# Gated delta-rule mixer with pooled branch, then convolved gated feed-forward layer

A Trainium2 kernel in Tile, and a series of changes to it. Each change is traced through the code, then its result is given.

The kernel runs one layer on 256 tokens of width 2048; each weight block listed in `srcs` is loaded on the sync queue, split into a high and a low F32R part, and handed out in list order by `weights()`. `gemm_b` and `gemm_a` accumulate three products per block in a two-slot `psm` PSUM pool and call `side()` once per 128-row step. In each of four head groups, `gdn` is a generator that `side()` advances by one `yield` at a time, so its masked Gram matrices, triangular inverse, DRAM round trips and output products are traced between the projection matmuls; `drain()` finishes it. `gdn` takes its PSUM from the four-slot `psg` pool and its SBUF from tags of the `mix` pool, which is closed before the feed-forward part. Dependencies follow the order in which the code traces accesses, and the framework adds the semaphores.

## The inputs

The reference program's inputs, by name, type and shape:

~~~text
x: float32 [1, 256, 2048]
norm_mix_w: float32 [1, 2048]
w_in: float32 [1, 2048, 14368]
conv_qkv_w: float32 [1, 4, 6144]
a_log: float32 [1, 16]
dt_bias: float32 [1, 16]
gdn_norm_w: float32 [1, 128]
pool_w: float32 [1, 4, 512, 512]
pool_scale: float32 [1, 2048]
w_out: float32 [1, 2048, 2048]
norm_ffn_w: float32 [1, 2048]
w_up: float32 [1, 2048, 11264]
conv_ffn_w: float32 [1, 3, 5632]
conv_ffn_b: float32 [1, 5632]
w_down: float32 [1, 5632, 2048]
norm_final_w: float32 [2048]
~~~

## The kernel

This version passes the check below.

~~~python
from contextlib import ExitStack
import concourse.bass as bass
import concourse.tile as tile
from concourse import bass_utils, mybir
from concourse._compat import with_exitstack
F32 = mybir.dt.float32
F32R = mybir.dt.float32r
I32 = mybir.dt.int32
AF = mybir.ActivationFunctionType
ALU = mybir.AluOpType
P = 128
S = 256
D = 2048
NH = 16
KD = D // P
DFF = 5632
KF = DFF // P
EPS = 1e-6
WINDOWS = (2, 4, 8, 16)
PAD = 16
C_Q, C_K, C_V, C_Z = 0, 2048, 4096, 6144
C_B, C_P, C_GA, C_GB = 8192, 8224, 10272, 12320
B0 = 32
NR = P // B0
AHEAD = 2
WAIT = 5
@with_exitstack
def kernel_body(
    ctx: ExitStack,
    tc: tile.TileContext,
    x: bass.AP,
    norm_mix_w: bass.AP,
    w_in: bass.AP,
    conv_qkv_w: bass.AP,
    a_log: bass.AP,
    dt_bias: bass.AP,
    gdn_norm_w: bass.AP,
    pool_w: bass.AP,
    pool_scale: bass.AP,
    w_out: bass.AP,
    norm_ffn_w: bass.AP,
    w_up: bass.AP,
    conv_ffn_w: bass.AP,
    conv_ffn_b: bass.AP,
    w_down: bass.AP,
    norm_final_w: bass.AP,
    out: bass.AP,
):
    nc = tc.nc
    mm = nc.tensor.matmul
    cpool = ctx.enter_context(tc.tile_pool(name="cpool", bufs=1))
    big = ctx.enter_context(tc.tile_pool(name="big", bufs=1))
    wpool = ctx.enter_context(tc.tile_pool(name="wpool", bufs=3))
    dpool = ctx.enter_context(tc.tile_pool(name="dram", bufs=2, space=bass.MemoryType.DRAM))
    psm = ctx.enter_context(tc.tile_pool(name="psm", bufs=2, space=bass.MemoryType.PSUM))
    psg = ctx.enter_context(tc.tile_pool(name="psg", bufs=4, space=bass.MemoryType.PSUM))
    cnt = [0]
    def nm(s):
        cnt[0] += 1
        return f"{s}_{cnt[0]}"
    def pg(shape=(P, 512)):
        return psg.tile(list(shape), F32, tag="g", name=nm("psg"))
    def cols(w, base, nk):
        return [w[c * 256 : (c + 1) * 256, base : base + 512].rearrange("(k p) f -> p k f", p=P)
                for c in range(nk // 2)]
    srcs = []
    for g in range(4):
        for base in (C_K, C_Q, C_V, C_P, C_GB):
            srcs += cols(w_in[0], base + 512 * g, KD)
            if g == 0 and base == C_K:
                srcs += [w_in[0, c * 1024 : (c + 1) * 1024, C_B : C_B + P].rearrange("(k p) f -> p k f", p=P)
                         for c in range(2)]
        srcs += cols(pool_w[0, g], 0, 4)
        for base in (C_Z, C_GA):
            srcs += cols(w_in[0], base + 512 * g, KD)
    for c in range(4):
        srcs += cols(w_out[0], 512 * c, KD)
    for c in range(DFF // 512):
        srcs += cols(w_up[0], 512 * c, KD) + cols(w_up[0], DFF + 512 * c, KD)
    for c in range(4):
        srcs += cols(w_down[0], 512 * c, KF)
    made = []
    taken = [0]
    def weights():
        begin(taken[0] + AHEAD + 1)
        taken[0] += 1
        return made[taken[0] - 1]
    def begin(n):
        while len(made) < min(len(srcs), n):
            src = srcs[len(made)]
            shape = list(src.shape)
            raw = wpool.tile(shape, F32, tag="raw", name=nm("raw"), bufs=4)
            nc.sync.dma_start(raw, src)
            hi = wpool.tile(shape, F32R, tag="whi", name=nm("whi"))
            nc.scalar.copy(hi, raw)
            lo = wpool.tile(shape, F32R, tag="wlo", name=nm("wlo"))
            nc.vector.tensor_tensor(lo, raw, hi.bitcast(F32), op=ALU.subtract)
            made.append((hi, lo))
    side_work = [iter(())]
    def side():
        next(side_work[0], None)
    def drain():
        for _ in side_work[0]:
            pass
    def gemm_b(rh, rl, nk):
        ps = psm.tile([P, 4, S], F32, tag="m", name=nm("psm"))
        for c in range(nk // 2):
            hi, lo = weights()
            for kk in range(2):
                k = 2 * c + kk
                for f in range(4):
                    w = hi[:, kk, f * P : (f + 1) * P]
                    mm(ps[:, f, :], w, rh(k), start=(k == 0 and f % 2 == 0), stop=False,
                       skip_group_check=True)
                    mm(ps[:, f, :], w, rl(k), start=False, stop=False, skip_group_check=True)
                for f in range(4):
                    mm(ps[:, f, :], lo[:, kk, f * P : (f + 1) * P], rh(k), start=False,
                       stop=(k == nk - 1), skip_group_check=True)
                side()
        return ps
    def gemm_a(lh, ll, nk):
        ps = psm.tile([P, 2, 512], F32, tag="m", name=nm("psm"))
        for c in range(nk // 2):
            hi, lo = weights()
            for kk in range(2):
                k = 2 * c + kk
                for t in range(2):
                    mm(ps[:, t, :], lh(k, t), hi[:, kk, :], start=(k == 0), stop=False)
                    mm(ps[:, t, :], ll(k, t), hi[:, kk, :], start=False, stop=False)
                    mm(ps[:, t, :], lh(k, t), lo[:, kk, :], start=False, stop=(k == nk - 1))
                side()
        return ps
    ones = cpool.tile([P, P], F32, name="ones")
    nc.gpsimd.memset(ones, 1.0)
    ident = cpool.tile([P, P], F32, name="ident")
    nc.gpsimd.affine_select(ident, ones, pattern=[[-1, P]], compare_op=ALU.is_equal, fill=0.0, base=0,
                            channel_multiplier=1)
    epsx = cpool.tile([P, 2], F32, name="epsx")
    nc.gpsimd.memset(epsx, -0.5)
    def mtile(i, shape, dt, name):
        return big.tile(shape, dt, tag=f"m{i}", name=name)
    mix = tc.tile_pool(name="mix", bufs=1)
    mp = mix.__enter__()
    nmrows = mp.tile([KD, P], F32, tag="w1", name="nmrows")
    nc.scalar.dma_start(nmrows, norm_mix_w[0].rearrange("(r p) -> r p", p=P))
    x0 = []
    for c in range(4):
        xc = mtile(c, [P, 2, 512], F32, f"x0_{c}")
        nc.sync.dma_start(xc, x[0, :, c * 512 : (c + 1) * 512].rearrange("(t p) d -> p t d", p=P))
        x0.append(xc)
        begin(c + 1)
    nmw = cpool.tile([P, KD], F32, name="nmw")
    pv = pg()
    nc.tensor.transpose(pv[:, :KD], nmrows, ident[:KD, :KD])
    nc.vector.tensor_copy(nmw, pv[:, :KD])
    xhi = big.tile([P, KD, S], F32R, tag="xhi", name="xhi")
    xlo = big.tile([P, KD, S], F32R, tag="xlo", name="xlo")
    for k2 in range(KD // 2):
        pt = pg([P, 2, S])
        for kk in range(2):
            k = 2 * k2 + kk
            for t in range(2):
                nc.tensor.transpose(pt[:, kk, t * P : (t + 1) * P], x0[k // 4][:, t, (k % 4) * P : (k % 4 + 1) * P],
                                    ident)
        for kk in range(2):
            k = 2 * k2 + kk
            nc.scalar.activation(xhi[:, k, :], pt[:, kk, :], AF.Copy, scale=nmw[:, k : k + 1])
            nc.vector.scalar_tensor_tensor(xlo[:, k, :], pt[:, kk, :], nmw[:, k : k + 1], xhi[:, k, :].bitcast(F32),
                                           op0=ALU.mult, op1=ALU.subtract)
    def xh(k):
        return xhi[:, k, :]
    def xl(k):
        return xlo[:, k, :]
    ps_k0 = gemm_b(xh, xl, KD)
    NV = 16 + 16 + 1 + KF
    V_PS, V_FFN, V_GDN, V_CB = 0, 16, 32, 33
    vrows = mp.tile([NV, P], F32, tag="th", name="vrows")
    for off, n, src in ((V_PS, 16, pool_scale), (V_FFN, 16, norm_ffn_w), (V_GDN, 1, gdn_norm_w), (V_CB, KF, conv_ffn_b)):
        nc.scalar.dma_start(vrows[off : off + n, :], src[0].rearrange("(r p) -> r p", p=P))
    cqrows = mp.tile([96, 2, P], F32, tag="cy", bufs=2, name="cqrows")
    nc.scalar.dma_start(cqrows, conv_qkv_w.rearrange("o j (r p) -> (o j r) p", p=P)
                        .rearrange("(a q) p -> q a p", a=2))
    cfrows = mp.tile([66, 2, P], F32, tag="cy", bufs=2, name="cfrows")
    nc.scalar.dma_start(cfrows, conv_ffn_w.rearrange("o j (r p) -> (o j r) p", p=P)
                        .rearrange("(a q) p -> q a p", a=2))
    alb = cpool.tile([P, NH], F32, name="alb")
    nc.scalar.dma_start(alb, a_log[0].partition_broadcast(P))
    dtb = cpool.tile([P, NH], F32, name="dtb")
    nc.scalar.dma_start(dtb, dt_bias[0].partition_broadcast(P))
    vec = cpool.tile([P, NV], F32, name="vec")
    pv = pg()
    nc.tensor.transpose(pv[:, :NV], vrows, ident[:NV, :NV])
    nc.vector.tensor_copy(vec, pv[:, :NV])
    cqw = cpool.tile([P, 192], F32, name="cqw")
    pv = pg()
    for a in range(2):
        nc.tensor.transpose(pv[:, a * 96 : (a + 1) * 96], cqrows[:, a, :], ident[:96, :96])
    nc.vector.tensor_scalar(cqw, pv[:, :192], 0.5, None, op0=ALU.mult)
    cfw = cpool.tile([P, 132], F32, name="cfw")
    pv = pg()
    for a in range(2):
        nc.tensor.transpose(pv[:, a * 66 : (a + 1) * 66], cfrows[:, a, :], ident[:66, :66])
    nc.vector.tensor_copy(cfw, pv[:, :132])
    psh = cpool.tile([P, 16], F32, name="psh")
    nc.vector.tensor_scalar(psh, vec[:, V_PS : V_PS + 16], 0.5, None, op0=ALU.mult)
    gw4 = cpool.tile([P, 1], F32, name="gw4")
    nc.vector.tensor_scalar(gw4, vec[:, V_GDN : V_GDN + 1], 0.25, None, op0=ALU.mult)
    def rstd_rows(ssq, dst):
        ms = cpool.tile([P, 2], F32, name=nm("ms"))
        nc.vector.tensor_scalar(ms, ssq, 1.0 / D, EPS, op0=ALU.mult, op1=ALU.add)
        rs = cpool.tile([P, 2], F32, name=nm("rs"))
        nc.gpsimd.tensor_tensor(rs, ms, epsx, op=ALU.pow)
        if dst is None:
            return rs
        pr = pg()
        for t in range(2):
            dg = cpool.tile([P, P], F32, tag="diag", bufs=2, name=nm("diag"))
            nc.vector.tensor_scalar(dg, ident, rs[:, t : t + 1], None, op0=ALU.mult)
            mm(pr[:, t * P : (t + 1) * P], ones, dg, start=True, stop=True)
        nc.vector.tensor_copy(dst, pr[:, :S])
        return rs
    ssq4 = cpool.tile([P, 2, 4], F32, tag="ssq4", name="ssq4a")
    for c in range(4):
        for t in range(2):
            junk = cpool.tile([P, 512], F32, tag="sqj", name=nm("junk"))
            nc.scalar.activation(junk, x0[c][:, t, :], AF.Square, accum_out=ssq4[:, t, c : c + 1])
    ssq = cpool.tile([P, 2], F32, name="ssq")
    nc.vector.tensor_reduce(ssq, ssq4, axis=mybir.AxisListType.X, op=ALU.add)
    rb1 = cpool.tile([P, S], F32, tag="rb", name="rb1")
    rstd_rows(ssq, rb1)
    rb4 = rb1.unsqueeze(1).to_broadcast([P, 4, S])
    tri1 = mp.tile([P, 2, P], F32, name="tri1")
    nc.gpsimd.affine_select(tri1[:, 0, :], ones, pattern=[[1, P]], compare_op=ALU.is_ge, fill=0.0, base=0,
                            channel_multiplier=-1)
    nc.gpsimd.tensor_copy(tri1[:, 1, :], ones)
    low = mp.tile([P, P], F32, name="low")
    nc.gpsimd.affine_select(low, ones, pattern=[[-1, P]], compare_op=ALU.is_gt, fill=0.0, base=0,
                            channel_multiplier=1)
    onesr = mp.tile([P, P], F32R, name="onesr")
    nc.vector.tensor_copy(onesr, ones)
    lowr = mp.tile([P, P], F32R, name="lowr")
    nc.vector.tensor_copy(lowr, low)
    def same_block(b, name, tag):
        e = mp.tile([P, P // b, b], F32, tag=tag, name=name)
        o3 = ones.rearrange("p (n b) -> p n b", b=b)
        nc.gpsimd.affine_select(e, o3, pattern=[[-b, P // b], [0, b]], compare_op=ALU.is_ge, fill=0.0,
                                base=0, channel_multiplier=1)
        nc.gpsimd.affine_select(e, e, pattern=[[b, P // b], [0, b]], compare_op=ALU.is_ge, fill=0.0,
                                base=b - 1, channel_multiplier=-1)
        return e
    eb = same_block(B0, "eb", "eb")
    idb = mp.tile([P, 8, B0], F32, name="idb")
    for cq in range(4):
        pr = slice(32 * cq, 32 * cq + 32)
        nc.gpsimd.affine_select(idb[pr], ones[pr, 0:1].unsqueeze(2).to_broadcast([32, 8, B0]),
                                pattern=[[-1, 8], [1, B0]], compare_op=ALU.is_equal, fill=0.0, base=-8 * cq,
                                channel_multiplier=0)
    tio = mp.tile([P, PAD], F32, name="tio")
    nc.gpsimd.iota(tio, pattern=[[1, PAD]], base=1, channel_multiplier=0, allow_small_or_imprecise_dtypes=True)
    icnt = mp.tile([P, 4, PAD], F32, name="icnt")
    for g, w in enumerate(WINDOWS):
        nc.vector.tensor_scalar(icnt[:, g, :], tio, float(w), None, op0=ALU.min)
    nc.vector.reciprocal(icnt, icnt)
    pba = pg([P, S])
    for c in range(2):
        hi, lo = weights()
        for kk in range(8):
            k = 8 * c + kk
            mm(pba, hi[:, kk, :], xhi[:, k, :], start=(k == 0), stop=False)
            mm(pba, hi[:, kk, :], xlo[:, k, :], start=False, stop=False)
            mm(pba, lo[:, kk, :], xhi[:, k, :], start=False, stop=(k == KD - 1))
    bat = mp.tile([32, S], F32, tag="u", name="bat")
    nc.vector.tensor_tensor(bat, pba[:32, :], rb1[:32, :], op=ALU.mult)
    pbt = pg([P, 2, 32])
    for t in range(2):
        nc.tensor.transpose(pbt[:, t, :], bat[:, t * P : (t + 1) * P], ident[:32, :32])
    beta = mp.tile([P, 2, NH], F32, name="beta")
    nc.scalar.activation(beta, pbt[:, :, 0:NH], AF.Tanh, scale=0.5)
    nc.vector.tensor_scalar(beta, beta, 0.5, 0.5, op0=ALU.mult, op1=ALU.add)
    av = mp.tile([P, 2, NH], F32, name="av")
    nc.vector.tensor_tensor(av, pbt[:, :, NH : 2 * NH], dtb.unsqueeze(1).to_broadcast([P, 2, NH]), op=ALU.add)
    na = mp.tile([P, 2, NH], F32, name="na")
    nc.vector.tensor_scalar(na, av, -1.0, None, op0=ALU.mult)
    nc.vector.tensor_tensor(na, na, av, op=ALU.min)
    uu = mp.tile([P, 2, NH], F32, name="uu")
    nc.scalar.activation(uu, na, AF.Exp)
    s1 = mp.tile([P, 2, NH], F32, name="s1")
    nc.vector.tensor_scalar(s1, uu, 2.0, None, op0=ALU.add)
    nc.vector.reciprocal(s1, s1)
    nc.vector.tensor_tensor(s1, s1, uu, op=ALU.mult)
    s2 = mp.tile([P, 2, NH], F32, name="s2")
    nc.vector.tensor_tensor(s2, s1, s1, op=ALU.mult)
    lp = mp.tile([P, 2, NH], F32, name="lp")
    nc.vector.tensor_scalar(lp, s2, 2.0 / 19.0, 2.0 / 17.0, op0=ALU.mult, op1=ALU.add)
    for n in (15, 13, 11, 9, 7, 5, 3, 1):
        nc.vector.tensor_tensor(lp, lp, s2, op=ALU.mult)
        nc.vector.tensor_scalar(lp, lp, 2.0 / n, None, op0=ALU.add)
    nc.vector.tensor_tensor(lp, lp, s1, op=ALU.mult)
    nc.vector.tensor_scalar(av, av, 0.0, None, op0=ALU.max)
    nc.vector.tensor_tensor(lp, lp, av, op=ALU.add)
    ea = mp.tile([P, NH], F32, name="ea")
    nc.scalar.activation(ea, alb, AF.Exp)
    nc.vector.tensor_scalar(ea, ea, -1.0, None, op0=ALU.mult)
    glog = mp.tile([P, 2, NH], F32, name="glog")
    nc.vector.tensor_tensor(glog, lp, ea.unsqueeze(1).to_broadcast([P, 2, NH]), op=ALU.mult)
    ghi = mp.tile([P, 2, NH], F32R, name="ghi")
    nc.vector.tensor_copy(ghi, glog)
    glo = mp.tile([P, 2, NH], F32, name="glo")
    nc.vector.tensor_tensor(glo, glog, ghi.bitcast(F32), op=ALU.subtract)
    half = mp.tile([P, 2, 1], F32, name="half")
    nc.gpsimd.memset(half, 0.5)
    mhi = []
    mlo = []
    def conv_silu(ps, kind, g, dst):
        gs = mp.tile([P, 4, S], F32, tag="th", name=nm("cgs"))
        nc.vector.tensor_tensor(gs, ps, rb4, op=ALU.mult)
        y = mp.tile([P, 4, S], F32, tag="cy", bufs=2, name=nm("cy"))
        for f in range(4):
            r = kind * 16 + 4 * g + f
            def w(j):
                return cqw[:, j * 48 + r : j * 48 + r + 1]
            nc.scalar.activation(y[:, f, :], gs[:, f, :], AF.Copy, scale=w(3))
            for j in (2, 1, 0):
                s = 3 - j
                nc.vector.scalar_tensor_tensor(y[:, f, s:], gs[:, f, : S - s], w(j), y[:, f, s:],
                                               op0=ALU.mult, op1=ALU.add)
        th = mp.tile([P, 4, S], F32, tag="th", name=nm("th"))
        nc.scalar.activation(th, y, AF.Tanh)
        nc.vector.scalar_tensor_tensor(dst, th, 1.0, y, op0=ALU.add, op1=ALU.mult)
    def gdn(g, kq, vT, res):
        ga0 = mp.tile([P, 4, 512], F32, tag="ga0", name=nm("ga0"))
        ga1 = mp.tile([P, 4, 256], F32, tag="ga1", name=nm("ga1"))
        vt = mp.tile([P, 2, 4, P], F32, tag="vt", name=nm("vt"))
        ssk = mp.tile([P, 2, 4], F32, tag="ssk", name=nm("ssk"))
        nk = mp.tile([P, 2, 4], F32, tag="nk", name=nm("nk"))
        sj = mp.tile([P, 2, 4], F32, tag="sj", name=nm("sj"))
        dec0 = mp.tile([P, 4, S], F32, tag="dec0", name=nm("dec0"))
        dec1 = mp.tile([P, 4, P], F32, tag="dec1", name=nm("dec1"))
        for hp in range(2):
            h0 = 2 * hp
            rx = []
            for part, gp in (("h", ghi.bitcast(F32)), ("l", glo)):
                r0 = mp.tile([P, 2, 2, P], F32R, tag="r0" + part, name=nm("r0"))
                r1 = mp.tile([P, 2, P], F32R, tag="r1" + part, name=nm("r1"))
                for i in range(2):
                    hh = 4 * g + h0 + i
                    nc.vector.tensor_scalar(r0[:, i], tri1, gp[:, 0, hh : hh + 1], None, op0=ALU.mult)
                    nc.vector.tensor_scalar(r1[:, i], tri1[:, 0, :], gp[:, 1, hh : hh + 1], None, op0=ALU.mult)
                rx.append((r0, r1))
            yield
            pd0 = pg([P, 2, S])
            pd1 = pg([P, 2, P])
            for n, (r0, r1) in enumerate(rx):
                mm(pd0, lowr, r0, start=(n == 0), stop=False, skip_group_check=True)
                mm(pd1, lowr, r1, start=(n == 0), stop=(n == 1), skip_group_check=True)
            for n, (r0, r1) in enumerate(rx):
                mm(pd0[:, :, P:S], onesr, r1, start=False, stop=(n == 1), skip_group_check=True)
            nc.scalar.activation(dec0[:, h0 : h0 + 2, :], pd0, AF.Exp)
            nc.scalar.activation(dec1[:, h0 : h0 + 2, :], pd1, AF.Exp)
            for d in (dec0[:, h0 : h0 + 2, 0:P], dec1[:, h0 : h0 + 2, :]):
                nc.gpsimd.affine_select(d, d, pattern=[[0, 2], [1, P]], compare_op=ALU.is_ge, fill=0.0, base=0,
                                        channel_multiplier=-1)
            yield
        for hp in range(2):
            h0 = 2 * hp
            hs = slice(h0, h0 + 2)
            grams = []
            for h in (h0, h0 + 1):
                pg0 = pg()
                mm(pg0, kq[:, h, 0, 0:P], kq[:, h, :, :], start=True, stop=True)
                pg1 = pg([P, 2, P])
                mm(pg1, kq[:, h, 0, P:S], kq[:, h, :, P:S], start=True, stop=True)
                jk = mp.tile([P, P], F32, tag="jk", name=nm("jk"))
                for t, src in ((0, pg0[:, 0:P]), (1, pg1[:, 0, :])):
                    nc.vector.tensor_tensor_reduce(jk, src, ident, scale=1.0, scalar=0.0, op0=ALU.mult,
                                                   op1=ALU.add, accum_out=ssk[:, t, h : h + 1])
                grams.append((pg0, pg1))
                yield
            nc.vector.tensor_scalar(ssk[:, :, hs], ssk[:, :, hs], EPS, None, op0=ALU.add)
            nc.gpsimd.tensor_tensor(nk[:, :, hs], ssk[:, :, hs], half.to_broadcast([P, 2, 2]), op=ALU.pow)
            nc.vector.reciprocal(sj[:, :, hs], ssk[:, :, hs])
            nc.vector.tensor_tensor(sj[:, :, hs], sj[:, :, hs], beta[:, :, 4 * g + h0 : 4 * g + h0 + 2], op=ALU.mult)
            for h in (h0, h0 + 1):
                pg0, pg1 = grams[h - h0]
                nc.vector.scalar_tensor_tensor(ga0[:, h, :].rearrange("p (a s) -> p a s", a=2),
                                               pg0.rearrange("p (a s) -> p a s", a=2), sj[:, 0, h : h + 1],
                                               dec0[:, h, :].unsqueeze(1).to_broadcast([P, 2, S]),
                                               op0=ALU.mult, op1=ALU.mult)
                nc.vector.scalar_tensor_tensor(ga1[:, h, :].rearrange("p (a s) -> p a s", a=2),
                                               pg1, sj[:, 1, h : h + 1],
                                               dec1[:, h, :].unsqueeze(1).to_broadcast([P, 2, P]),
                                               op0=ALU.mult, op1=ALU.mult)
                yield
        def lt(h, t):
            return ga0[:, h, 0:P] if t == 0 else ga1[:, h, 0:P]
        cd = mp.tile([P, 2, 2, 2, B0], F32, tag="cd", name=nm("cd"))
        for r in range(NR):
            rs = slice(B0 * r, B0 * (r + 1))
            for t, gt in ((0, ga0), (1, ga1)):
                nc.gpsimd.tensor_copy(cd[rs, :, t], gt[rs, :, rs].rearrange("p (a i) c -> p a i c", a=2))
        cdd = dpool.tile([8, P, B0], F32, tag="cdd", name=nm("cdd"))
        nc.sync.dma_start(cdd.rearrange("q p i -> p q i"), cd.rearrange("p a t i c -> p (a t i) c"))
        lb = mp.tile([P, B0, B0], F32, tag="T", name=nm("lb"))
        for cq in range(4):
            nc.sync.dma_start(lb[32 * cq : 32 * cq + 32], cdd.rearrange("q (r j) i -> (q r) j i", j=B0))
        yield
        for h in (0, 1):
            pvt = pg([P, 2, P])
            for t in range(2):
                nc.tensor.transpose(pvt[:, t, :], vT[:, h, t * P : (t + 1) * P], ident)
            for t in range(2):
                nc.scalar.activation(vt[:, t, h, :], pvt[:, t, :], AF.Copy, scale=nk[:, t, h : h + 1])
            yield
        for h in (2, 3):
            yield
            pvt = pg([P, 2, P])
            for t in range(2):
                nc.tensor.transpose(pvt[:, t, :], vT[:, h, t * P : (t + 1) * P], ident)
            for t in range(2):
                nc.scalar.activation(vt[:, t, h, :], pvt[:, t, :], AF.Copy, scale=nk[:, t, h : h + 1])
        for _ in range(WAIT):
            yield
        tb = mp.tile([P, 8, B0], F32, tag="tb", name=nm("tb"))
        tmp = mp.tile([P, 8, B0], F32, tag="tmp", name=nm("tmp"))
        nc.vector.tensor_copy(tb, idb)
        for j in range(B0 - 1):
            tv = tmp[:, :, j + 1 :]
            nc.vector.tensor_tensor(tv, lb[:, j, j + 1 :].unsqueeze(1).to_broadcast([P, 8, B0 - 1 - j]),
                                    tb[:, :, j : j + 1].to_broadcast([P, 8, B0 - 1 - j]), op=ALU.mult)
            nc.vector.tensor_tensor(tb[:, :, j + 1 :], tb[:, :, j + 1 :], tv, op=ALU.subtract)
            if j % 3 == 2:
                yield
        tbd = dpool.tile([32, 4, 8 * B0], F32, tag="tbd", name=nm("tbd"))
        for cq in range(4):
            nc.sync.dma_start(tbd[:, cq], tb[32 * cq : 32 * cq + 32].rearrange("p c i -> p (c i)"))
        tct = mp.tile([P, 8, B0], F32, tag="r1l", name=nm("tct"))
        nc.sync.dma_start(tct, tbd.rearrange("(q r) a (c i) -> q (r a c) i", q=8, i=B0).rearrange("q p i -> p q i"))
        for _ in range(WAIT + 1):
            yield
        tcm = mp.tile([P, 8, B0], F32, tag="r1h", name=nm("tcm"))
        nc.vector.transpose(tcm.rearrange("p q c -> p (q c)"), tct.rearrange("p q c -> p (q c)"))
        Ta = mp.tile([P, 8, P], F32, tag="T", name=nm("T"))
        TTa = mp.tile([P, 8, P], F32, tag="TT", name=nm("TT"))
        for hf in range(2):
            for tc_, dst in ((tcm, Ta), (tct, TTa)):
                qs = slice(4 * hf, 4 * hf + 4)
                nc.gpsimd.tensor_tensor(dst[:, qs].rearrange("p q (r c) -> p q r c", c=B0),
                                        tc_[:, qs].unsqueeze(2).to_broadcast([P, 4, NR, B0]),
                                        eb.unsqueeze(1).to_broadcast([P, 4, NR, B0]), op=ALU.mult)
            yield
        probs = [(t, i) for t in range(2) for i in range(2)]
        T = [Ta[:, 4 * hp : 4 * hp + 4].rearrange("p (t i) c -> p t i c", t=2) for hp in range(2)]
        TT = [TTa[:, 4 * hp : 4 * hp + 4].rearrange("p (t i) c -> p t i c", t=2) for hp in range(2)]
        U = []
        for hp in range(2):
            pu = pg([P, 2, 2, P])
            for t, i in probs:
                mm(pu[:, t, i, :], lt(2 * hp + i, t), T[hp][:, t, i, :], start=True, stop=True)
            u = mp.tile([P, 2, 2, P], F32, tag="U", bufs=2, name=nm("U"))
            nc.scalar.copy(u, pu)
            U.append(u)
            yield
        for hp in range(2):
            px = pg([P, 2, 2, P])
            for t, i in probs:
                mm(px[:, t, i, :], TT[hp][:, t, i, :], U[hp][:, t, i, :], start=True, stop=True)
            for o in (0, 64):
                nc.vector.tensor_scalar(T[hp][o + 32 : o + 64, :, :, o : o + 32],
                                        px[o + 32 : o + 64, :, :, o : o + 32], -1.0, None, op0=ALU.mult)
            yield
        for hp in range(2):
            pt = pg([P, 2, 2, P])
            for t, i in probs:
                nc.tensor.transpose(pt[:, t, i, :], T[hp][:, t, i, :], ident)
            nc.scalar.copy(TT[hp], pt)
            yield
        lo, up = slice(0, 64), slice(64, 128)
        U = []
        for hp in range(2):
            pu = pg([P, 2, 2, 64])
            for t, i in probs:
                mm(pu[up, t, i, :], lt(2 * hp + i, t)[lo, up], T[hp][lo, t, i, lo], start=True, stop=True)
            u = mp.tile([P, 2, 2, 64], F32, tag="U", bufs=2, name=nm("U"))
            nc.scalar.copy(u[up], pu[up])
            U.append(u)
        yield
        for hp in range(2):
            px = pg([P, 2, 2, 64])
            for t, i in probs:
                mm(px[lo, t, i, :], U[hp][up, t, i, :], TT[hp][up, t, i, up], start=True, stop=True)
            nc.vector.tensor_scalar(TT[hp][lo, :, :, up], px[lo], -1.0, None, op0=ALU.mult)
        yield
        w1 = mp.tile([P, 4, P], F32, tag="w1", name=nm("w1"))
        w2 = mp.tile([P, 4, P], F32, tag="w2", name=nm("w2"))
        pw = pg([P, 4, P])
        for h in range(4):
            mm(pw[:, h, :], TT[h // 2][:, 0, h % 2, :], vt[:, 0, h, :], start=True, stop=True)
        nc.scalar.copy(w1, pw)
        yield
        pr = pg([P, 4, P])
        for h in range(4):
            mm(pr[:, h, :], ga0[:, h, P : 2 * P], w1[:, h, :], start=True, stop=True)
        nc.vector.tensor_tensor(vt[:, 1], vt[:, 1], pr, op=ALU.subtract)
        yield
        pw = pg([P, 4, P])
        for h in range(4):
            mm(pw[:, h, :], TT[h // 2][:, 1, h % 2, :], vt[:, 1, h, :], start=True, stop=True)
        nc.scalar.copy(w2, pw)
        yield
        on = mp.tile([P, 4, S], F32, tag="dec0", name=nm("on"))
        ro = mp.tile([P, 2, 4], F32, tag="ro", name=nm("ro"))
        pos = []
        o2 = []
        for hp in range(2):
            hs = slice(2 * hp, 2 * hp + 2)
            po = pg([P, 2, S])
            for i in range(2):
                h = 2 * hp + i
                mm(po[:, i, :], w1[:, h, :], ga0[:, h, 256:512], start=(i == 0), stop=False,
                   skip_group_check=True)
                mm(po[:, i, P:S], w2[:, h, :], ga1[:, h, P : 2 * P], start=False, stop=True,
                   skip_group_check=True)
            q2 = kq[:, hs, 1, :]
            nc.gpsimd.tensor_tensor(q2, q2, q2, op=ALU.mult)
            nc.gpsimd.tensor_scalar(q2, q2, EPS * P, None, op0=ALU.mult)
            o2 = kq[:, hs, 0, :]
            nc.scalar.activation(o2, po, AF.Square, scale=float(P) ** -0.5)
            nc.gpsimd.tensor_tensor(o2, o2, q2, op=ALU.add)
            nc.scalar.copy(on[:, hs, :], po)
            yield
        yield
        pn = pg([P, 2, 4])
        for t in range(2):
            for h in range(4):
                mm(pn[:, t, h : h + 1], kq[:, h, 0, t * P : (t + 1) * P], ones[:, 0:1], start=True, stop=True)
        nc.vector.tensor_scalar(ro, pn, EPS * EPS * P, None, op0=ALU.add)
        nc.gpsimd.tensor_tensor(ro, ro, epsx[:, 0:1].unsqueeze(2).to_broadcast([P, 2, 4]), op=ALU.pow)
        row = dpool.tile([P, 8], F32, tag="row", name=nm("row"))
        nc.sync.dma_start(row, ro.rearrange("p t h -> p (t h)"))
        rob = mp.tile([P, 8 * P], F32, tag="T", name=nm("rob"))
        nc.sync.dma_start(rob, row.rearrange("k q -> (k q)").partition_broadcast(P))
        for _ in range(WAIT + 2):
            yield
        for hp in range(2):
            oh = on[:, 2 * hp : 2 * hp + 2, :].rearrange("p i (t k) -> p i t k", t=2)
            rv = rob.rearrange("p (k t h) -> p h t k", t=2, h=4)[:, 2 * hp : 2 * hp + 2]
            nc.gpsimd.tensor_tensor(oh, oh, rv, op=ALU.mult)
        res.append(on)
    for g in range(4):
        kq = mp.tile([P, 4, 2, S], F32, tag="kq", bufs=1, name=nm("kq"))
        vT = mp.tile([P, 4, S], F32, tag="vT", bufs=1, name=nm("vT"))
        for kind, dst in ((1, kq[:, :, 0, :]), (0, kq[:, :, 1, :]), (2, vT)):
            ps = ps_k0 if kind == 1 and g == 0 else gemm_b(xh, xl, KD)
            conv_silu(ps, kind, g, dst)
        res = []
        side_work[0] = gdn(g, kq, vT, res)
        win = WINDOWS[g]
        ps = gemm_b(xh, xl, KD)
        phi = mp.tile([P, 4, S], F32R, tag="phi", name=nm("phi"))
        plo = mp.tile([P, 4, S], F32R, tag="plo", name=nm("plo"))
        for hf in range(2):
            fs = slice(2 * hf, 2 * hf + 2)
            u = mp.tile([P, 2, PAD + S], F32, tag="u", name=nm("u"))
            nc.gpsimd.memset(u[:, :, 0:PAD], 0.0)
            nc.vector.tensor_tensor(u[:, :, PAD:], ps[:, fs, :], rb4[:, fs, :], op=ALU.mult)
            src = u
            sh = 1
            k = 0
            while sh < win:
                nx = mp.tile([P, 2, PAD + S], F32, tag=f"ws{k % 2}", name=nm("ws"))
                if 2 * sh < win:
                    nc.gpsimd.memset(nx[:, :, 0:sh], 0.0)
                nc.gpsimd.tensor_tensor(nx[:, :, sh:], src[:, :, sh:], src[:, :, : PAD + S - sh], op=ALU.add)
                src = nx
                sh *= 2
                k += 1
            pl = mp.tile([P, 2, PAD + S], F32, tag=f"ws{k % 2}", name=nm("pl"))[:, :, PAD:]
            nc.gpsimd.tensor_scalar(pl, src[:, :, PAD:], 1.0 / win, None, op0=ALU.mult)
            nc.gpsimd.tensor_tensor(pl[:, :, 0:PAD], src[:, :, PAD : 2 * PAD],
                                    icnt[:, g, :].unsqueeze(1).to_broadcast([P, 2, PAD]), op=ALU.mult)
            nc.gpsimd.tensor_tensor(pl, pl, u[:, :, PAD:], op=ALU.subtract)
            nc.scalar.copy(phi[:, fs, :], pl)
            nc.vector.tensor_tensor(plo[:, fs, :], pl, phi[:, fs, :].bitcast(F32), op=ALU.subtract)
        ps = gemm_b(xh, xl, KD)
        tb = mp.tile([P, 4, S], F32, tag="th", name=nm("tb"))
        nc.vector.tensor_tensor(tb, ps, rb4, op=ALU.mult)
        nc.scalar.activation(tb, tb, AF.Tanh, scale=0.5)
        ps = gemm_b(lambda k: phi[:, k, :], lambda k: plo[:, k, :], 4)
        yb = mp.tile([P, 4, S], F32, tag="cy", bufs=2, name=nm("yb"))
        for f in range(4):
            nc.scalar.activation(yb[:, f, :], ps[:, f, :], AF.Copy, scale=psh[:, 4 * g + f : 4 * g + f + 1])
        nc.vector.scalar_tensor_tensor(yb, tb, 1.0, yb, op0=ALU.add, op1=ALU.mult)
        ps = gemm_b(xh, xl, KD)
        tz = mp.tile([P, 4, S], F32, tag="th", name=nm("tz"))
        sz = mp.tile([P, 4, S], F32, tag="cy", bufs=2, name=nm("sz"))
        nc.vector.tensor_tensor(sz, ps, rb4, op=ALU.mult)
        nc.scalar.activation(tz, sz, AF.Tanh, scale=0.5)
        nc.vector.scalar_tensor_tensor(sz, tz, 1.0, sz, op0=ALU.add, op1=ALU.mult)
        ps = gemm_b(xh, xl, KD)
        ta = mp.tile([P, 4, S], F32, tag="th", name=nm("ta"))
        nc.vector.tensor_tensor(ta, ps, rb4, op=ALU.mult)
        nc.scalar.activation(ta, ta, AF.Tanh, scale=0.5)
        nc.vector.scalar_tensor_tensor(sz, ta, 1.0, sz, op0=ALU.add, op1=ALU.mult)
        drain()
        nc.vector.scalar_tensor_tensor(sz, res[0], gw4, sz, op0=ALU.mult, op1=ALU.mult)
        nc.vector.tensor_tensor(sz, sz, yb, op=ALU.add)
        mh = mtile(g, [P, 4, S], F32R, f"mhi{g}")
        ml = mtile(4 + g, [P, 4, S], F32R, f"mlo{g}")
        nc.scalar.copy(mh, sz)
        nc.vector.tensor_tensor(ml, sz, mh.bitcast(F32), op=ALU.subtract)
        mhi.append(mh)
        mlo.append(ml)
    mix.__exit__(None, None, None)
    def at(tiles):
        return lambda k, t: tiles[k // 4][:, k % 4, t * P : (t + 1) * P]
    fp = ctx.enter_context(tc.tile_pool(name="ffn", bufs=1))
    xt = fp.tile([P, 2, D], F32, name="xt")
    nc.scalar.dma_start(xt, x[0].rearrange("(t p) d -> p t d", p=P))
    fhi = big.tile([P, KD, S], F32R, tag="xhi", name="fhi")
    flo = big.tile([P, KD, S], F32R, tag="xlo", name="flo")
    ssq4 = cpool.tile([P, 2, 4], F32, tag="ssq4", name="ssq4b")
    for c in range(4):
        ps = gemm_a(at(mhi), at(mlo), KD)
        xs = xt[:, :, c * 512 : (c + 1) * 512]
        nc.vector.tensor_tensor(xs, xs, ps, op=ALU.add)
        for t in range(2):
            jk = cpool.tile([P, 512], F32, tag="sqj", name=nm("sqj"))
            nc.scalar.activation(jk, xs[:, t, :], AF.Square, accum_out=ssq4[:, t, c : c + 1])
        for k2 in range(2):
            pt = pg([P, 2, S])
            for kk in range(2):
                k = 4 * c + 2 * k2 + kk
                for t in range(2):
                    nc.tensor.transpose(pt[:, kk, t * P : (t + 1) * P], xt[:, t, k * P : (k + 1) * P], ident)
            for kk in range(2):
                k = 4 * c + 2 * k2 + kk
                nw = vec[:, V_FFN + k : V_FFN + k + 1]
                nc.scalar.activation(fhi[:, k, :], pt[:, kk, :], AF.Copy, scale=nw)
                nc.vector.scalar_tensor_tensor(flo[:, k, :], pt[:, kk, :], nw, fhi[:, k, :].bitcast(F32),
                                               op0=ALU.mult, op1=ALU.subtract)
    ssq2 = cpool.tile([P, 2], F32, name="ssq2")
    nc.vector.tensor_reduce(ssq2, ssq4, axis=mybir.AxisListType.X, op=ALU.add)
    rb2 = cpool.tile([P, S], F32, tag="rb", name="rb2")
    rstd_rows(ssq2, rb2)
    hhi = []
    hlo = []
    rb2b = rb2.unsqueeze(1).to_broadcast([P, 4, S])
    for c in range(DFF // 512):
        ps = gemm_b(lambda k: fhi[:, k, :], lambda k: flo[:, k, :], KD)
        gs = fp.tile([P, 4, S], F32, tag="gs", bufs=2, name=nm("gs"))
        nc.vector.tensor_tensor(gs, ps, rb2b, op=ALU.mult)
        y = fp.tile([P, 4, S], F32, tag="y", name=nm("y"))
        for f in range(4):
            r = 4 * c + f
            nc.vector.tensor_scalar(y[:, f, :], gs[:, f, :], cfw[:, 2 * KF + r : 2 * KF + r + 1],
                                    vec[:, V_CB + r : V_CB + r + 1], op0=ALU.mult, op1=ALU.add)
            for j in (1, 0):
                s = 2 - j
                nc.vector.scalar_tensor_tensor(y[:, f, s:], gs[:, f, : S - s], cfw[:, j * KF + r : j * KF + r + 1],
                                               y[:, f, s:], op0=ALU.mult, op1=ALU.add)
        nc.scalar.activation(y, y, AF.Gelu)
        nc.gpsimd.tensor_tensor(y, y, rb2b, op=ALU.mult)
        ps = gemm_b(lambda k: fhi[:, k, :], lambda k: flo[:, k, :], KD)
        nc.vector.tensor_tensor(gs, ps, y, op=ALU.mult)
        if c < 4:
            hh = mtile(c, [P, 4, S], F32R, f"hhi{c}")
            hl = mtile(4 + c, [P, 4, S], F32R, f"hlo{c}")
        else:
            hh = fp.tile([P, 4, S], F32R, name=f"hhi{c}")
            hl = fp.tile([P, 4, S], F32R, name=f"hlo{c}")
        nc.scalar.copy(hh, gs)
        nc.vector.tensor_tensor(hl, gs, hh.bitcast(F32), op=ALU.subtract)
        hhi.append(hh)
        hlo.append(hl)
    nfin = big.tile([P, D], F32, tag="xhi", name="nfin")
    nc.scalar.dma_start(nfin, norm_final_w.partition_broadcast(P))
    ssq5 = cpool.tile([P, 2, 4], F32, name="ssq5")
    for c in range(4):
        ps = gemm_a(at(hhi), at(hlo), KF)
        xs = xt[:, :, c * 512 : (c + 1) * 512]
        nc.vector.tensor_tensor(xs, xs, ps, op=ALU.add)
        for t in range(2):
            jk = cpool.tile([P, 512], F32, tag="sqj", name=nm("sqj"))
            nc.scalar.activation(jk, xs[:, t, :], AF.Square, accum_out=ssq5[:, t, c : c + 1])
    ssq6 = cpool.tile([P, 2], F32, name="ssq6")
    nc.vector.tensor_reduce(ssq6, ssq5, axis=mybir.AxisListType.X, op=ALU.add)
    rs = rstd_rows(ssq6, None)
    for c in range(4):
        for t in range(2):
            xs = xt[:, t, c * 512 : (c + 1) * 512]
            nc.vector.scalar_tensor_tensor(xs, xs, rs[:, t : t + 1], nfin[:, c * 512 : (c + 1) * 512],
                                           op0=ALU.mult, op1=ALU.mult)
            nc.sync.dma_start(out[0, t * P : (t + 1) * P, c * 512 : (c + 1) * 512], xs)
_INS = ["x", "norm_mix_w", "w_in", "conv_qkv_w", "a_log", "dt_bias", "gdn_norm_w", "pool_w", "pool_scale",
        "w_out", "norm_ffn_w", "w_up", "conv_ffn_w", "conv_ffn_b", "w_down", "norm_final_w"]
_OUTS = [((1, 256, 2048), "float32")]
def kernel(**inputs):
    import numpy as _np
    import concourse.bacc as _bacc
    import concourse.tile as _tile
    from concourse import mybir as _mybir
    from concourse.bass_utils import run_bass_kernel_spmd as _run
    nc = _bacc.Bacc("TRN2", target_bir_lowering=False, num_devices=1)
    arrays, args = {}, []
    for name in _INS:
        a = _np.ascontiguousarray(inputs[name])
        if a.dtype.kind in "iu":
            a = a.astype(_np.int64)
        arrays[f"in_{name}_dram"] = a
        args.append(nc.dram_tensor(f"in_{name}_dram", a.shape, _mybir.dt.from_np(a.dtype), kind="ExternalInput").ap())
    for i, (shape, dtype) in enumerate(_OUTS):
        dt = _mybir.dt.from_np(_np.dtype(dtype))
        args.append(nc.dram_tensor(f"out_{i}_dram", shape, dt, kind="ExternalOutput").ap())
    with _tile.TileContext(nc, schedule_with_timeline_sim=True) as tc:
        kernel_body(tc, *args)
    r = _run(nc, [arrays], core_ids=[0])
    got = tuple(r.results[0][f"out_{i}_dram"] for i in range(len(_OUTS)))
    return got[0]
~~~

## The check

Each version is built for the chip and then run in the instruction-level simulator with its race detector on. The run must end, and the outputs must be finite and agree with the reference within bounds. A version can fail by a data race (a PSUM bank conflict among them), a semaphore race, a deadlock, NaN or inf, wrong values, a read of memory that it has not written, or a refusal by the build. The simulator fills memory that was never written with NaN and refuses most reads of bytes that still belong to an earlier tile. Tile gives a tile its slot at its first write; tiles of one tag take their slots in the order in which the code first writes them, while other ready work may be reordered; a deadlock over slots is found when the kernel is built.

## Change 1, to the kernel above

~~~diff
--- before.py
+++ after.py
@@ -435,7 +435,14 @@
             nc.sync.dma_start(tbd[:, cq], tb[32 * cq : 32 * cq + 32].rearrange("p c i -> p (c i)"))
         tct = mp.tile([P, 8, B0], F32, tag="r1l", name=nm("tct"))
         nc.sync.dma_start(tct, tbd.rearrange("(q r) a (c i) -> q (r a c) i", q=8, i=B0).rearrange("q p i -> p q i"))
-        for _ in range(WAIT + 1):
+        for h in range(4):
+            yield
+            pvt = pg([P, 2, P])
+            for t in range(2):
+                nc.tensor.transpose(pvt[:, t, :], vT[:, h, t * P : (t + 1) * P], ident)
+            for t in range(2):
+                nc.scalar.activation(vt[:, t, h, :], pvt[:, t, :], AF.Copy, scale=nk[:, t, h : h + 1])
+        for _ in range(WAIT - 3):
             yield
         tcm = mp.tile([P, 8, B0], F32, tag="r1h", name=nm("tcm"))
         nc.vector.transpose(tcm.rearrange("p q c -> p (q c)"), tct.rearrange("p q c -> p (q c)"))
@@ -451,29 +458,27 @@
         probs = [(t, i) for t in range(2) for i in range(2)]
         T = [Ta[:, 4 * hp : 4 * hp + 4].rearrange("p (t i) c -> p t i c", t=2) for hp in range(2)]
         TT = [TTa[:, 4 * hp : 4 * hp + 4].rearrange("p (t i) c -> p t i c", t=2) for hp in range(2)]
+        pairs = [(slice(o, o + 32), slice(o + 32, o + 64)) for o in (0, 64)]
         U = []
         for hp in range(2):
-            pu = pg([P, 2, 2, P])
+            pu = pg([P, 2, 2, 32])
             for t, i in probs:
-                mm(pu[:, t, i, :], lt(2 * hp + i, t), T[hp][:, t, i, :], start=True, stop=True)
-            u = mp.tile([P, 2, 2, P], F32, tag="U", bufs=2, name=nm("U"))
-            nc.scalar.copy(u, pu)
+                for lo, up in pairs:
+                    mm(pu[up, t, i, :], lt(2 * hp + i, t)[lo, up], T[hp][lo, t, i, lo], start=True, stop=True)
+            u = mp.tile([P, 2, 2, 32], F32, tag="U", bufs=2, name=nm("U"))
+            for lo, up in pairs:
+                nc.scalar.copy(u[up], pu[up])
             U.append(u)
-            yield
+        yield
         for hp in range(2):
-            px = pg([P, 2, 2, P])
+            px = pg([P, 2, 2, 32])
             for t, i in probs:
-                mm(px[:, t, i, :], TT[hp][:, t, i, :], U[hp][:, t, i, :], start=True, stop=True)
-            for o in (0, 64):
-                nc.vector.tensor_scalar(T[hp][o + 32 : o + 64, :, :, o : o + 32],
-                                        px[o + 32 : o + 64, :, :, o : o + 32], -1.0, None, op0=ALU.mult)
-            yield
-        for hp in range(2):
-            pt = pg([P, 2, 2, P])
-            for t, i in probs:
-                nc.tensor.transpose(pt[:, t, i, :], T[hp][:, t, i, :], ident)
-            nc.scalar.copy(TT[hp], pt)
-            yield
+                for lo, up in pairs:
+                    mm(px[up, t, i, :], TT[hp][up, t, i, up], U[hp][up, t, i, :], start=True, stop=True)
+            for lo, up in pairs:
+                nc.vector.tensor_scalar(T[hp][up, :, :, lo], px[up], -1.0, None, op0=ALU.mult)
+                nc.vector.transpose(TT[hp][lo, :, :, up], T[hp][up, :, :, lo])
+        yield
         lo, up = slice(0, 64), slice(64, 128)
         U = []
         for hp in range(2):
~~~

The change refills `vt` from `vT` after the `tct` load and rebuilds the first merge step of the inverse from 32-wide blocks, using `nc.vector.transpose` to update `TT`. Two things are to be checked: whether matmul operands and PSUM outputs starting at partitions 32 and 96 are placements the build accepts, and whether `T` and `TT` hold matching merged 64-wide blocks when the next step reads them.

The first product reads `lt(2 * hp + i, t)[lo, up]` and `T[hp][lo, t, i, lo]` at partitions 0 or 64 and writes `pu[up, t, i, :]` at 32 or 96. The second reads `TT` and `U` at 32 or 96 and writes `px[up, t, i, :]` there. The Trainium skill's page "TensorE: Matmul & The Clock Gate" takes the row tile from the inputs and the column tile from the output, at 0/32/64/96, so all four placements are legal. Only `pu[up]` and `px[up]` are read back, so the unwritten quadrants are never touched.

`Ta` and `TTa` start as 32-wide diagonal blocks, zero elsewhere through `eb`. `lt` is the transposed factor, so `px` is T22·L21·T11, and its negative goes to `T[hp][up, :, :, lo]`. `nc.vector.transpose` flips its four 32×32 blocks, one per (t, i), into `TT[hp][lo, :, :, up]`. The next step reads `T` at 0–63 by 0–63 and `TT` at 64–127 by 64–127: both are merged.

The `vt` refill repeats the same values before `w1`, and its 4 + 2 yields equal `WAIT + 1`.

Verdict: it passes the check.

Result: the version passed the check.

## Change 2, to the kernel above

~~~diff
--- before.py
+++ after.py
@@ -77,8 +77,8 @@
         srcs += cols(w_out[0], 512 * c, KD)
     for c in range(DFF // 512):
         srcs += cols(w_up[0], 512 * c, KD) + cols(w_up[0], DFF + 512 * c, KD)
-    for c in range(4):
-        srcs += cols(w_down[0], 512 * c, KF)
+    down = [cols(w_down[0], 512 * c, KF) for c in range(4)]
+    srcs += [down[c][kp] for kp in range(KF // 2) for c in range(4)]
     made = []
     taken = [0]
     def weights():
~~~

The change reorders the `w_down` entries of `srcs`, so that the four column blocks of each `kp` follow one another. Two things are to be checked: whether the order in which `gemm_a(at(hhi), at(hlo), KF)` calls `weights()` matches the order of those entries, and whether `srcs` still lists each `w_down` block exactly once.

`weights()` returns `made[taken[0] - 1]`, and `begin` fills `made` strictly in the order of `srcs`. The last loop calls `gemm_a(at(hhi), at(hlo), KF)` once for each of four 512-column blocks. Each call takes KF // 2 = 22 entries and pairs its c-th entry with hidden rows `k = 2 * c + kk`. Call n of the 88 therefore wants `down[n // 22][n % 22]`, while the new list supplies `down[n % 4][n // 4]`.

These agree only for n = 0, 29, 58 and 87. Already n = 1 supplies `down[1][0]`, which is columns 512–1023 of rows 0–255. It is multiplied by hidden rows 256–511 and added into output columns 0–511.

The comprehension visits 22 × 4 pairs, so every block is listed exactly once and no call runs short. Each block also has the same shape, [128, 2, 512], so nothing in the build or in the slots can notice. All four sums in `ps` are finite but combine wrong rows with wrong columns; `xs` adds them to `xt`, and `out` carries wrong values everywhere.

Verdict: it gives wrong values.

Result: the version gave wrong values.

~~~text
output 0 (1, 256, 2048): relative error 1.288e+00 (under 2e-2 is asked for); farthest at (0, 56, 18): 22.3724308013916 for -24.28923988342285
~~~

## Change 3, to the kernel above

~~~diff
--- before.py
+++ after.py
@@ -404,20 +404,6 @@
         for cq in range(4):
             nc.sync.dma_start(lb[32 * cq : 32 * cq + 32], cdd.rearrange("q (r j) i -> (q r) j i", j=B0))
         yield
-        for h in (0, 1):
-            pvt = pg([P, 2, P])
-            for t in range(2):
-                nc.tensor.transpose(pvt[:, t, :], vT[:, h, t * P : (t + 1) * P], ident)
-            for t in range(2):
-                nc.scalar.activation(vt[:, t, h, :], pvt[:, t, :], AF.Copy, scale=nk[:, t, h : h + 1])
-            yield
-        for h in (2, 3):
-            yield
-            pvt = pg([P, 2, P])
-            for t in range(2):
-                nc.tensor.transpose(pvt[:, t, :], vT[:, h, t * P : (t + 1) * P], ident)
-            for t in range(2):
-                nc.scalar.activation(vt[:, t, h, :], pvt[:, t, :], AF.Copy, scale=nk[:, t, h : h + 1])
         for _ in range(WAIT):
             yield
         tb = mp.tile([P, 8, B0], F32, tag="tb", name=nm("tb"))
@@ -435,7 +421,14 @@
             nc.sync.dma_start(tbd[:, cq], tb[32 * cq : 32 * cq + 32].rearrange("p c i -> p (c i)"))
         tct = mp.tile([P, 8, B0], F32, tag="r1l", name=nm("tct"))
         nc.sync.dma_start(tct, tbd.rearrange("(q r) a (c i) -> q (r a c) i", q=8, i=B0).rearrange("q p i -> p q i"))
-        for _ in range(WAIT + 1):
+        for h in range(4):
+            yield
+            pvt = pg([P, 2, P])
+            for t in range(2):
+                nc.tensor.transpose(pvt[:, t, :], vT[:, h, t * P : (t + 1) * P], ident)
+            for t in range(2):
+                nc.scalar.activation(vt[:, t, h, :], pvt[:, t, :], AF.Copy, scale=nk[:, t, h : h + 1])
+        for _ in range(WAIT - 3):
             yield
         tcm = mp.tile([P, 8, B0], F32, tag="r1h", name=nm("tcm"))
         nc.vector.transpose(tcm.rearrange("p q c -> p (q c)"), tct.rearrange("p q c -> p (q c)"))
@@ -550,10 +543,11 @@
         kq = mp.tile([P, 4, 2, S], F32, tag="kq", bufs=1, name=nm("kq"))
         vT = mp.tile([P, 4, S], F32, tag="vT", bufs=1, name=nm("vT"))
         for kind, dst in ((1, kq[:, :, 0, :]), (0, kq[:, :, 1, :]), (2, vT)):
+            if kind == 2:
+                res = []
+                side_work[0] = gdn(g, kq, vT, res)
             ps = ps_k0 if kind == 1 and g == 0 else gemm_b(xh, xl, KD)
             conv_silu(ps, kind, g, dst)
-        res = []
-        side_work[0] = gdn(g, kq, vT, res)
         win = WINDOWS[g]
         ps = gemm_b(xh, xl, KD)
         phi = mp.tile([P, 4, S], F32R, tag="phi", name=nm("phi"))
~~~

The change installs `gdn` as side work before the `kind == 2` projection and moves the transposes that fill `vt` behind the `tct` load. Two things are to be checked: whether the `side()` calls inside that `gemm_b` stop short of any read of `vT` before `conv_silu` writes it, and whether all four heads of `vt` are filled before the `w1` matmuls read them.

`gemm_b(xh, xl, KD)` calls `side()` once per k, so the `kind == 2` projection advances `gdn` 16 times. Before any read of `vT`, the generator yields 4 times for the decays, 8 for the Gram matrices, once after `lb`, 5 for `WAIT`, 10 in the `j` loop (`j % 3 == 2` for j = 2 to 29) and once at the head of the `for h in range(4)` loop. That is 29 yields, so the first transpose of `vT` is traced by call 30. Call 16 stops at the third `WAIT` yield. `conv_silu` for `vT` is traced directly after that projection, ahead of call 17. What the 16 calls do read is `kq`, and both its halves were written by kinds 1 and 0.

Calls 30 to 33 transpose heads 0 to 3, and each writes `vt[:, t, h, :]` for t = 0 and 1, scaled by `nk` from the Gram stage. The `w1` matmuls are traced in call 45, after the Ta, U and merge yields. All eight slices therefore have a writer ahead of them, and the reads depend on those writes.

Verdict: it passes the check.

Result: the version passed the check.

## Change 4, to the kernel above

~~~diff
--- before.py
+++ after.py
@@ -59,7 +59,9 @@
         cnt[0] += 1
         return f"{s}_{cnt[0]}"
     def pg(shape=(P, 512)):
-        return psg.tile(list(shape), F32, tag="g", name=nm("psg"))
+        import sys as _s
+        n_=nm("psg"); print("PSG",n_,shape,_s._getframe(1).f_lineno)
+        return psg.tile(list(shape), F32, tag="g", name=n_)
     def cols(w, base, nk):
         return [w[c * 256 : (c + 1) * 256, base : base + 512].rearrange("(k p) f -> p k f", p=P)
                 for c in range(nk // 2)]
@@ -550,10 +552,11 @@
         kq = mp.tile([P, 4, 2, S], F32, tag="kq", bufs=1, name=nm("kq"))
         vT = mp.tile([P, 4, S], F32, tag="vT", bufs=1, name=nm("vT"))
         for kind, dst in ((1, kq[:, :, 0, :]), (0, kq[:, :, 1, :]), (2, vT)):
+            if kind == 2:
+                res = []
+                side_work[0] = gdn(g, kq, vT, res)
             ps = ps_k0 if kind == 1 and g == 0 else gemm_b(xh, xl, KD)
             conv_silu(ps, kind, g, dst)
-        res = []
-        side_work[0] = gdn(g, kq, vT, res)
         win = WINDOWS[g]
         ps = gemm_b(xh, xl, KD)
         phi = mp.tile([P, 4, S], F32R, tag="phi", name=nm("phi"))
~~~

The change prints each `psg` allocation from `pg` and installs `gdn` as side work before the `kind == 2` projection, leaving the body of `gdn` as it was. Two things are to be checked: whether `pg` still returns a distinctly named tile of tag `g`, and whether the `side()` calls inside that `gemm_b` stop short of any read of `vT` before `conv_silu` writes it.

`pg` stores `nm("psg")` in `n_`, and `nm` increments `cnt[0]` on every call, so each name is new. The tile is still taken from `psg` with tag `g` and the same shape. `print` acts while the kernel is being built and adds no instruction, so this place holds.

The `kind == 2` projection runs 8 weight blocks with two `side()` calls each, 16 in all. `gdn` yields 4 times for the decays, 8 for the Gram matrices and once after the `lb` loads: 13. Call 14 therefore enters `for h in (0, 1)` and traces `nc.tensor.transpose(pvt[:, t, :], vT[:, h, t * P : (t + 1) * P], ident)`; call 15 does the same for head 1. Only after `gemm_b` returns does `conv_silu(ps, kind, g, dst)` trace the write of `vT`.

Dependencies follow that order, so the transposes wait for no writer. In group 0 the `vT` slot has never been written and holds NaN, and the first transpose fills its half of `pvt` with NaN.

Verdict: it produces NaN or inf.

Result: the version produced NaN or inf.

~~~text
NonfiniteError: psg_155_1238 has 16384 nan elements, 100%
~~~

## Change 5, to the kernel above

~~~diff
--- before.py
+++ after.py
@@ -435,7 +435,14 @@
             nc.sync.dma_start(tbd[:, cq], tb[32 * cq : 32 * cq + 32].rearrange("p c i -> p (c i)"))
         tct = mp.tile([P, 8, B0], F32, tag="r1l", name=nm("tct"))
         nc.sync.dma_start(tct, tbd.rearrange("(q r) a (c i) -> q (r a c) i", q=8, i=B0).rearrange("q p i -> p q i"))
-        for _ in range(WAIT + 1):
+        for h in range(4):
+            yield
+            pvt = pg([P, 2, P])
+            for t in range(2):
+                nc.tensor.transpose(pvt[:, t, :], vT[:, h, t * P : (t + 1) * P], ident)
+            for t in range(2):
+                nc.scalar.activation(vt[:, t, h, :], pvt[:, t, :], AF.Copy, scale=nk[:, t, h : h + 1])
+        for _ in range(WAIT - 3):
             yield
         tcm = mp.tile([P, 8, B0], F32, tag="r1h", name=nm("tcm"))
         nc.vector.transpose(tcm.rearrange("p q c -> p (q c)"), tct.rearrange("p q c -> p (q c)"))
~~~

The change replaces part of the wait after the `tct` load with a second pass that transposes `vT` and writes `vt` for all four heads. Two things are to be checked: whether `vT` and `nk` still hold the values used by the first pass, and whether the second write of `vt` precedes both the `w1` matmuls and the subtraction into `vt[:, 1]`.

`vT` has `bufs=1` and one writer per group, the `kind == 2` `conv_silu`. The next group's write is traced only after `drain()` has run this generator to its end. `nk` is written once for each `hp` by the `pow` in the Gram stage, and no later line of `gdn` writes it. The second pass, traced in calls 34 to 37 of the generator, thus reads the same operands as the first and stores the same products. Each `pvt` is read by its two activations before the next one is requested, so the four `psg` slots keep turning. Four yields plus `WAIT - 3` = 2 make the previous 6.

Between the two passes `gdn` traces only the `tb` recurrence and its DRAM round trip, and neither reads `vt`. The `w1` matmuls, the first readers, follow `tcm`, `Ta`, both merge stages and the write of `TT[hp][lo, :, :, up]`. The subtraction into `vt[:, 1]` follows `w1` again, because its `pr` is computed from `w1`. The rewrite therefore lands ahead of both and cannot undo the subtraction.

Verdict: it passes the check.

Result: the version passed the check.

## Change 6, on top of change 3

~~~diff
--- before.py
+++ after.py
@@ -421,14 +421,7 @@
             nc.sync.dma_start(tbd[:, cq], tb[32 * cq : 32 * cq + 32].rearrange("p c i -> p (c i)"))
         tct = mp.tile([P, 8, B0], F32, tag="r1l", name=nm("tct"))
         nc.sync.dma_start(tct, tbd.rearrange("(q r) a (c i) -> q (r a c) i", q=8, i=B0).rearrange("q p i -> p q i"))
-        for h in range(4):
-            yield
-            pvt = pg([P, 2, P])
-            for t in range(2):
-                nc.tensor.transpose(pvt[:, t, :], vT[:, h, t * P : (t + 1) * P], ident)
-            for t in range(2):
-                nc.scalar.activation(vt[:, t, h, :], pvt[:, t, :], AF.Copy, scale=nk[:, t, h : h + 1])
-        for _ in range(WAIT - 3):
+        for _ in range(WAIT + 1):
             yield
         tcm = mp.tile([P, 8, B0], F32, tag="r1h", name=nm("tcm"))
         nc.vector.transpose(tcm.rearrange("p q c -> p (q c)"), tct.rearrange("p q c -> p (q c)"))
@@ -543,11 +536,10 @@
         kq = mp.tile([P, 4, 2, S], F32, tag="kq", bufs=1, name=nm("kq"))
         vT = mp.tile([P, 4, S], F32, tag="vT", bufs=1, name=nm("vT"))
         for kind, dst in ((1, kq[:, :, 0, :]), (0, kq[:, :, 1, :]), (2, vT)):
-            if kind == 2:
-                res = []
-                side_work[0] = gdn(g, kq, vT, res)
             ps = ps_k0 if kind == 1 and g == 0 else gemm_b(xh, xl, KD)
             conv_silu(ps, kind, g, dst)
+        res = []
+        side_work[0] = gdn(g, kq, vT, res)
         win = WINDOWS[g]
         ps = gemm_b(xh, xl, KD)
         phi = mp.tile([P, 4, S], F32R, tag="phi", name=nm("phi"))
~~~

The change removes the loop after the `tct` load that transposes `vT` into `vt`, restores `WAIT + 1` yields, and installs `gdn` after the three projections. Two things are to be checked: whether `gdn` starts only once `conv_silu` has written both halves of `kq`, and whether some remaining instruction writes every head of `vt` before the `w1` matmuls read it.

`side_work[0] = gdn(g, kq, vT, res)` stands after the three-way loop, and a generator body runs only when `side()` or `drain()` advances it. The first such call lies in the following `gemm_b`. By then `conv_silu` has been traced for kind 1 into `kq[:, :, 0, :]`, kind 0 into `kq[:, :, 1, :]` and kind 2 into `vT`. This place holds.

In the version it starts from, the activations in the loop after the `tct` load are the only lines that fill `vt`. With them gone, three accesses remain: the `w1` matmuls read `vt[:, 0, h, :]`, `nc.vector.tensor_tensor(vt[:, 1], vt[:, 1], pr, op=ALU.subtract)` reads and writes the other half, and the second `pw` group reads that half. `vT` and `nk` are still computed, but nothing consumes them.

The first access to `vt` in group 0 is thus the `w1` matmul's read of bytes that no instruction has written. The subtraction has the same fault in `vt[:, 1]`. It comes later because `pr` depends on `w1`, the copy of that first `pw`.

Verdict: it reads memory that it has not written, or goes out of bounds.

Result: the version read memory that it had not written, or went out of bounds.

~~~text
RuntimeError: Attempt to read data for sbuf tensor vt_132_1195 (id: 163) accessed memory that's uninitialized
~~~

## Change 7, on top of change 3

~~~diff
--- before.py
+++ after.py
@@ -543,11 +543,10 @@
         kq = mp.tile([P, 4, 2, S], F32, tag="kq", bufs=1, name=nm("kq"))
         vT = mp.tile([P, 4, S], F32, tag="vT", bufs=1, name=nm("vT"))
         for kind, dst in ((1, kq[:, :, 0, :]), (0, kq[:, :, 1, :]), (2, vT)):
-            if kind == 2:
-                res = []
-                side_work[0] = gdn(g, kq, vT, res)
             ps = ps_k0 if kind == 1 and g == 0 else gemm_b(xh, xl, KD)
             conv_silu(ps, kind, g, dst)
+        res = []
+        side_work[0] = gdn(g, kq, vT, res)
         win = WINDOWS[g]
         ps = gemm_b(xh, xl, KD)
         phi = mp.tile([P, 4, S], F32R, tag="phi", name=nm("phi"))
~~~

The change installs `gdn` as side work after all three projections, leaving the `vt` transposes behind the `tct` load. Two things are to be checked: whether `vt` is filled from a complete `vT` before the `w1` matmuls read it, and whether `drain()` runs the remaining steps of `gdn` to their end, without a slot deadlock, before `res[0]` is read.

`gdn` is now created after `conv_silu` has been traced for kinds 1, 0 and 2, so `kq` and `vT` are whole before its first step. Its yields up to the `vt` loop are 4 + 8 + 1 + 5 + 10 = 28, plus one at the head of each `h`. Calls 30 to 33 therefore transpose heads 0 to 3 and write `vt[:, t, h, :]` for both t. The `w1` matmuls come in call 45 and depend on those writes.

The generator has 57 yields in all, so call 58 reaches `res.append(on)`. The five later projections give 16 + 16 + 4 + 16 + 16 = 68 calls. It ends inside the last one; `drain()` finds the iterator exhausted and `res[0]` exists.

For slots, the most `psg` tiles held together are four: `pg0` and `pg1` for two heads. The `ga0` and `ga1` products read them before another `pg` call, and the projections use `psm` only. Shared tags follow one another the same way: `lb`, `Ta` and `rob` in `T` are each written after the last read of the one before.

Verdict: it passes the check.

Result: the version passed the check.
